# A change to a kernel

A Trainium2 kernel in Tile for eight cores. Each change is traced through the code before it is run; then its result is given, and at the end why.

## The inputs

From the reference program:

~~~python
D_MODEL = 1024
BATCH = 1
SEQ = 256
DEPTH = 2
DEC_BATCH = 1
DEC_SEQ = 256
PAST_LEN = 128
HEAD_DIM = 64
N_HEADS_A = 8
N_KV_A = 2
N_HEADS_B = 8
N_KV_B = 2
WIDTH_A = N_HEADS_A * HEAD_DIM
WIDTH_B = N_HEADS_B * HEAD_DIM
KVW_A = N_KV_A * HEAD_DIM
KVW_B = N_KV_B * HEAD_DIM
MIX_WIDTH = WIDTH_A + WIDTH_B
IN_WIDTH = WIDTH_A + 2 * KVW_A + WIDTH_B + 2 * KVW_B
Q_BLOCK = 128
BAND_BLOCK = 128
WINDOW = 128
ROPE_THETA = 10000.0
GRID_W = 64
D_FF = 2816
CONV_W = 3
D_PLE = 256
NORM_EPS = 1e-5
QK_EPS = 1e-6
ALPHA = (2 * DEPTH) ** 0.25
BETA = (8 * DEPTH) ** -0.25
kernel_name = 'hymba_axial_window_sink_encoder'
F32 = jnp.float32
_drawn_inputs = setup_float32
def setup_float32(seed: int = 0) -> dict:
    key = jax.random.key(0)
    ks = jax.random.split(key, 24)
    nrm = lambda k, shp, s: jax.random.normal(k, shp, F32) * s
    return {
        'x_prompt': nrm(ks[0], (BATCH, SEQ, D_MODEL), 1.0),
        'x_sample': nrm(ks[1], (DEC_BATCH, DEC_SEQ, D_MODEL), 1.0),
        'p_prompt': nrm(ks[2], (DEPTH, BATCH, SEQ, D_PLE), 1.0),
        'p_sample': nrm(ks[3], (DEPTH, DEC_BATCH, DEC_SEQ, D_PLE), 1.0),
        'ln0_g': 1.0 + nrm(ks[4], (D_MODEL,), 0.02),
        'ln0_b': nrm(ks[5], (D_MODEL,), 0.02),
        'w_in': nrm(ks[6], (DEPTH, D_MODEL, IN_WIDTH), D_MODEL ** -0.5),
        'q_norm': 1.0 + nrm(ks[7], (DEPTH, HEAD_DIM), 0.02),
        'k_norm': 1.0 + nrm(ks[8], (DEPTH, HEAD_DIM), 0.02),
        'sink': nrm(ks[9], (DEPTH, N_HEADS_B), 1.0),
        'out_norm_a': 1.0 + nrm(ks[10], (DEPTH, WIDTH_A), 0.02),
        'out_norm_b': 1.0 + nrm(ks[11], (DEPTH, WIDTH_B), 0.02),
        'w_out': nrm(ks[12], (DEPTH, MIX_WIDTH, D_MODEL), BETA * MIX_WIDTH ** -0.5),
        'ln1_g': 1.0 + nrm(ks[13], (DEPTH, D_MODEL), 0.02),
        'ln1_b': nrm(ks[14], (DEPTH, D_MODEL), 0.02),
        'w_up': nrm(ks[15], (DEPTH, D_MODEL, 2 * D_FF), D_MODEL ** -0.5),
        'conv_w': nrm(ks[16], (DEPTH, CONV_W, D_FF), CONV_W ** -0.5),
        'conv_b': nrm(ks[17], (DEPTH, D_FF), 0.01),
        'w_down': nrm(ks[18], (DEPTH, D_FF, D_MODEL), BETA * D_FF ** -0.5),
        'ln2_g': 1.0 + nrm(ks[19], (DEPTH, D_MODEL), 0.02),
        'ln2_b': nrm(ks[20], (DEPTH, D_MODEL), 0.02),
        'w_ple': nrm(ks[21], (DEPTH, D_PLE, D_MODEL), BETA * D_PLE ** -0.5),
        'w_ple_gate': nrm(ks[22], (DEPTH, D_MODEL, D_MODEL), D_MODEL ** -0.5),
        'b_ple_gate': nrm(ks[23], (DEPTH, D_MODEL), 0.01),
    }
def setup_float32(seed=0):
    import zlib
    import numpy as np
    out = dict(_drawn_inputs(seed))
    spreads = {}
    factors = {'q_norm': 8.0,
     'k_norm': 8.0,
     'sink': 8.0,
     'out_norm_a': 6.965,
     'out_norm_b': 7.031,
     'conv_b': 8.0,
     'b_ple_gate': 8.0}
    for name, (base, spread) in spreads.items():
        noise = np.random.default_rng([zlib.crc32(name.encode()), seed]).standard_normal(out[name].shape)
        drawn = base * np.exp(spread * noise) if base else spread * noise
        out[name] = __import__('jax').numpy.asarray(drawn.astype(out[name].dtype))
    for name, factor in factors.items():
        out[name] = (out[name] * factor).astype(out[name].dtype)
    return out
def setup_inputs():
    return {k: jnp.asarray(v).astype(jnp.bfloat16) for k, v in setup_float32(0).items()}
~~~

## The kernel

This version passes the check below. Parts that the changes do not touch are left out, as marked.

~~~python
import math
import numpy as np
import ml_dtypes
from concourse import mybir, bass
F32 = mybir.dt.float32
BF = mybir.dt.bfloat16
H = mybir.dt.float16
AF = mybir.ActivationFunctionType
ALU = mybir.AluOpType
ET = mybir.EngineType
D, S, FF = 1024, 256, 2816
FC = FF // 8
ALPHA = 4.0 ** 0.25
NEG = -1e30
EPS = 1e-5
QKE = 1e-6
ALL8 = ("core_a", "core_b", "hbm")
def input_shard_spec():
    return {
        "w_in": (None, None, "core_a"),
        "conv_w": (None, None, ALL8),
        "conv_b": (None, ALL8),
        "w_down": (None, ALL8, None),
    }
# ... lines 25 to 65 left out
def kernel(tc, ins, outs):
    nc = tc.nc
    PE, DVE, ACT, POOL, SP = nc.tensor, nc.vector, nc.scalar, nc.gpsimd, nc.sync
    t_fix, t_typ = _tables()
    d_fix = nc.inline_tensor(t_fix, name="c_fix")
    d_typ = nc.inline_tensor(t_typ, name="c_typ")
    def mm(out, l, r, start, stop):
        return PE.matmul(out, lhsT=l, rhs=r, start=start, stop=stop)
    with tc.tile_pool(name="const", bufs=1) as cp, tc.tile_pool(name="w", bufs=1) as wp, \
            tc.tile_pool(name="exch", bufs=1) as ep, tc.tile_pool(name="act", bufs=1) as ap, \
            tc.tile_pool(name="psum", bufs=8, space=bass.MemoryType.PSUM) as pp, \
            tc.manual_schedule(engines={ET.PE, ET.DVE, ET.Activation, ET.Pool}):
        def ps(shape, dt=F32):
            return pp.tile(shape, dt, name="ps", tag="ps")
        def T(shape, dt, name, bufs=1, tag=None):
            return ap.tile(shape, dt, name=name, bufs=bufs, tag=tag or name)
        def F1(shape, name):
            full = ap.tile([128, 512], F32, name=name, tag="f2k", bufs=7)
            return full[0:shape[0]]
        o_all = ep.tile([128, 8, 64], H, name="o_all")
        xt_all = [ep.tile([128, 2, 8, 4, 64], H, name=f"xt_all{i}") for i in range(2)]
        acc = ep.tile([128, 8, 512], H, name="acc")
        fin = [xt_all[0][:, i].bitcast(BF).rearrange("p r k t -> p r (k t)") for i in range(2)]
        x_tok = T([128, 4, 1024], BF, "x_tok", tag="b8b")
        xin = (ins["x_prompt"], ins["x_sample"])
        win = [wp.tile([128, 8, 256], BF, name=f"win{l}") for l in range(2)]
        wo_ = wp.tile([128, 8, 1024], BF, name="wo")
        wo = [wo_, wo_]
        whl = wp.tile([128, 8, 512], H, name="whl", tag="wd1")
        whi, wlo = whl[:, :, 0:256], whl[:, :, 256:512]
        wg = wp.tile([128, 8, 1024], BF, name="wg")
        wpl = wp.tile([128, 2, 1024], BF, name="wpl")
        wu = [wp.tile([128, 8, 2 * FC], BF, name="wu0"), None]
        wd = [wp.tile([128, 3, 1024], BF, name="wd0"), None]
# ... lines 100 to 102 left out
        fix = cp.tile([128, 641], F32, name="fix")
        rows0 = cp.tile([16, 128], BF, name="rows0")
# ... lines 105 to 111 left out
        identf, pair, npair = (fix[:, 257 + i * 128:257 + (i + 1) * 128] for i in range(3))
        chain = []
        depth = [5]
        def load(out, in_):
            i = SP.dma_start(out=out, in_=in_)
            if len(chain) >= depth[0]:
                tc.add_manual_dep(
                    i.ins, chain[-depth[0]].ins.name,
                    mybir.DependencyInfo(mybir.DependencyClass.Sync, mybir.DependencyReason.DATA),
                    reason="load pacing",
                )
            chain.append(i)
        def kview(name, l):
            return ins[name][l].rearrange("(k p) n -> p k n", p=128)
        def load_in(l, ld):
            w = kview("w_in", l)
            ld(win[l][:, :, 0:128], w[:, :, bass.ds(sub * 128, 128)])
            for j in range(2):
                ld(win[l][:, :, 128 + j * 64:192 + j * 64], w[:, :, bass.ds((sub // 2) * 64 + 512 + j * 128, 64)])
        def load_rows(t, name, l):
            w = kview(name, l)
            for i in range(w.shape[1]):
                load(t[:, i, :], w[:, i, :])
        def load_up(l):
            if l == 1:
                wu[1] = wp.tile([128, 8, 2 * FC], BF, name="wu1")
            w = kview("w_up", l)
            for c0, n in ((0, 176), (176, 176)):
                for gv in range(2):
                    load(wu[l][:, :, gv * FC + c0:gv * FC + c0 + n], w[:, :, bass.ds(pid * FC + gv * FF + c0, n)])
        def load_down(l):
            if l == 1:
                wd[1] = wp.tile([128, 3, 1024], BF, name="wd1", tag="wd1")
            for k in range(3):
                n = 128 if k < 2 else 96
                load(wd[l][0:n, k, :], ins["w_down"][l][k * 128:k * 128 + n, :])
        def load_gate(l):
            load_rows(wg, "w_ple_gate", l)
            load_rows(wpl, "w_ple", l)
        def plain(out, in_):
            SP.dma_start(out=out, in_=in_)
        def x_load(a):
            SP.dma_start(out=x_tok[:, a, :], in_=xin[a // 2][0, (a % 2) * 128:(a % 2) * 128 + 128, :])
# ... lines 155 to 157 left out
        tt = cp.tile([128, 528], F32, name="tt")
        SP.dma_start(out=tt[:], in_=d_typ[bass.ds(typ, 1)].rearrange("a p c -> (a p) c"))
        SP.dma_start(out=fix[:, 64:641], in_=d_fix[:, 64:641])
# ... lines 161 to 164 left out
        gqk = cp.tile([128, 2, 2, 64], BF, name="gqk")
# ... lines 166 to 168 left out
        snk = cp.tile([128, 2, 2], BF, name="snk")
        for l in range(2):
            SP.dma_start(out=snk[:, l, :], in_=ins["sink"][l:l + 1, bass.ds(sub * 2, 2)].to_broadcast([128, 2]))
        rows = cp.tile([80, 128], BF, name="rows")
        x_own2 = T([128, 2, 512], BF, "x_own2", 7, tag="f2k")
        vb = cp.tile([128, 10, 512], BF, name="vb")
        bg = cp.tile([2, 2, 512], BF, name="bg")
        crow = cp.tile([8, FC], BF, name="crow")
# ... lines 177 to 180 left out
        for s in range(2):
            for h in range(2):
                SP.dma_start(out=x_own2[h * 64:(h + 1) * 64, s, :], in_=xin[s][0, bass.ds(sub * 64, 64), h * 512:(h + 1) * 512])
        for i in range(0, 8, 2):
            load(wo_[:, i:i + 2, :], kview("w_out", 0)[:, i:i + 2, :])
        SP.dma_start(out=rows[64:72, :], in_=ins["out_norm_a"][:].rearrange("l (k p) -> (l k) p", p=128))
        SP.dma_start(out=rows[72:80, :], in_=ins["out_norm_b"][:].rearrange("l (k p) -> (l k) p", p=128))
        for i, nm in enumerate(("ln1_g", "ln1_b", "ln2_g", "ln2_b")):
            SP.dma_start(out=rows[i * 16:(i + 1) * 16, :], in_=ins[nm][:].rearrange("l (k p) -> (l k) p", p=128))
        SP.dma_start(out=bg[:], in_=ins["b_ple_gate"][:].rearrange("l (q f) -> q l f", q=2))
        for l in range(2):
            SP.dma_start(out=crow[l * 4:l * 4 + 3, :], in_=ins["conv_w"][l])
            SP.dma_start(out=crow[l * 4 + 3:l * 4 + 4, :], in_=ins["conv_b"][l:l + 1, :])
        for s, nm in enumerate(("p_prompt", "p_sample")):
            for l in range(2):
                SP.dma_start(out=p_in2[l * 64:l * 64 + 64, s, :], in_=ins[nm][l, 0, bass.ds(sub * 64, 64), :])
        load_up(0)
        load_gate(0)
        load_down(0)
        depth[0] = 2
        for i, nm in ((2, "ln1_g"), (4, "ln1_b"), (6, "ln2_g"), (8, "ln2_b")):
            for h in range(2):
                load(vb[h * 64:(h + 1) * 64, i:i + 2, :], ins[nm][:, h * 512:(h + 1) * 512].unsqueeze(0).to_broadcast([64, 2, 512]))
        load_in(1, load)
        nhalf = cp.tile([128, 6], F32, name="nhalf")
        DVE.memset(nhalf[:], -0.5)
        ACT.preload_act_table_set("exp_and_others")
        identb = cp.tile([128, 128], BF, name="identb")
        DVE.tensor_copy(identb[:], ident)
        t = ps([128, 16], BF)
        PE.transpose(t[:], rows0[:], identb[0:16, 0:16])
        gbT = cp.tile([128, 8, 2], BF, name="gbT")
        DVE.tensor_copy(gbT[:].rearrange("p k g -> p g k"), t[:].rearrange("p (g k) -> p g k", g=2))
        g0 = cp.tile([128, 8], F32, name="g0")
        DVE.tensor_copy(g0[:], t[:, 0:8])
        c12 = cp.tile([2, 256], F32, name="c12")
        gT = cp.tile([128, 80], F32, name="gT")
        tab = cp.tile([128, 2, 2, 2, 3, 64], F32, name="tab")
        gm = cp.tile([128, 2, 2, 2, 64], F32, name="gm")
        snf = cp.tile([128, 2, 2], F32, name="snf")
        ccol = cp.tile([128, 3, 8], F32, name="ccol")
        pT = cp.tile([128, 2, 128], BF, name="pT")
        nsnk = cp.tile([128, 2, 2], F32, name="nsnk")
        epsr = cp.tile([1, 130], F32, name="epsr")
# ... lines 225 to 227 left out
        def tables(l):
            for w in range(2):
                POOL.tensor_scalar(gm[:, l, w, 0, :], in0=gqk[:, l, w, :], scalar1=1.0, scalar2=isA, op0=ALU.subtract, op1=ALU.mult)
                POOL.tensor_scalar(gm[:, l, w, 0, :], in0=gm[:, l, w, 0, :], scalar1=1.0, scalar2=(1.0, 8.0)[w], op0=ALU.add, op1=ALU.mult)
                POOL.tensor_copy(
# ... lines 233 to 235 left out
                for c in range(2):
# ... lines 237 to 239 left out
                    POOL.tensor_tensor(o, in0=i0, in1=i1, op=ALU.mult)
        def make_gT():
            t = ps([128, 80], BF)
            PE.transpose(t[:], rows[:], identb[0:80, 0:80])
            ACT.activation(gT[:], t[:], AF.Copy)
        def consts_b():
# ... lines 246 to 251 left out
            DVE.tensor_scalar(p_in[:], in0=p_in2[:, 0, :], scalar1=isA, scalar2=None, op0=ALU.mult)
            DVE.scalar_tensor_tensor(p_in[:], in0=p_in2[:, 1, :], scalar=isB, in1=p_in[:], op0=ALU.mult, op1=ALU.add)
            t = ps([128, 2, 128], BF)
            for k in range(2):
                PE.transpose(t[:, k, :], p_in[:, k * 128:(k + 1) * 128], identb[:])
            ACT.activation(pT[:], t[:], AF.Copy)
        def warm(n):
            t = ps([128, 512])
            for _ in range(n):
                mm(t[:], ident, cb[:, 0:512], True, True)
        outs_all = [x[:] for x in (o_all, xt_all[0], xt_all[1], acc)]
        with tc.collective(replica_groups=[list(range(8))], shared_outs=outs_all, sems=20) as cc:
            def sem(l, i):
                return cc.sems[l * 9 + i]
            def stat_tile():
                t = ps([128, 2])
                mm(t[:], epsr[:, 0:128], epsr[:, 128:130], True, False)
                return t
            def half(dst, st, i, **kw):
                c = slice(i * 256, i * 256 + 256)
                DVE.scalar_tensor_tensor(dst[:, c], accum_out=st[:, i, 0:1], op1=ALU.add, **{k: (v[:, c] if k in ("in0", "in1") else v) for k, v in kw.items()})
                junk = T([128, 256], H, "junk", 2)
                ACT.activation(junk[:], dst[:, c], AF.Square, accum_out=st[:, i, 1:2])
            def normalise(h, st, t, xn, w=4):
                mm(t[:], npair, st[:, 0], False, False)
                mm(t[:], npair, st[:, 1], False, True)
                if w:
                    warm(w)
                va = T([128, 4], F32, "va")
                DVE.tensor_copy(va[:, 0:2], t[:])
                DVE.scalar_tensor_tensor(va[:, 2:3], in0=va[:, 0:1], scalar=va[:, 0:1], in1=va[:, 1:2], op0=ALU.mult, op1=ALU.add)
                DVE.tensor_scalar(va[:, 2:3], in0=va[:, 2:3], scalar1=-1.0, scalar2=EPS, op0=ALU.mult, op1=ALU.max)
                POOL.tensor_tensor(va[:, 3:4], in0=va[:, 2:3], in1=nhalf[:, 0:1], op=ALU.pow)
                DVE.tensor_scalar(xn[:], in0=h[:], scalar1=va[:, 0:1], scalar2=va[:, 3:4], op0=ALU.add, op1=ALU.mult)
            def gather(xn, gi, l, slot, sm):
                t = ps([128, 4, 128], H)
                xs = T([128, 2, 4, 64], H, "xs")
                dst = xt_all[slot]
                for c in range(4):
                    PE.transpose(t[:, c, :], xn[:, c * 128:(c + 1) * 128], ident)
                for pc, h in ((0, 0), (0, 1), (1, 0), (1, 1)):
                    for c in range(2):
                        kb = h * 4 + pc * 2 + c
                        gc, bc = (gT[:, i * 16 + l * 8 + kb:i * 16 + l * 8 + kb + 1] for i in (gi, gi + 1))
                        o, i = xs[:, pc, h * 2 + c, :], t[:, pc * 2 + c, h * 64:(h + 1) * 64]
                        if (pc, h) == (1, 1):
                            ACT.activation(o, i, AF.Identity, scale=gc, bias=bc)
                        else:
                            DVE.tensor_scalar(o, in0=i, scalar1=gc, scalar2=bc, op0=ALU.mult, op1=ALU.add)
                for pc in range(2):
                    cc.remote_dma_broadcast_einops(
                        dst[:, pc].rearrange("p r k t -> p r (k t)"), xs[:, pc].rearrange("p k t -> p (k t)"),
                        remote_sem=sm[pc], repeat="R p f -> S p R f")
                return xs
            def resid(xn, vi):
                xa = T([128, 512], F32, "xa")
                DVE.scalar_tensor_tensor(xa[:], in0=xn[:], scalar=ALPHA, in1=vb[:, vi, :], op0=ALU.mult, op1=ALU.mult)
                DVE.scalar_tensor_tensor(xa[:], in0=vb[:, vi + 2 if vi else 1, :], scalar=ALPHA, in1=xa[:], op0=ALU.mult, op1=ALU.add)
                return xa
            def arrived(slot, sm):
                for pc in range(2):
                    cc.wait_inc(sm[pc], 16, acquire=[xt_all[slot][:, pc]])
            KB = [((kb % 4) // 2, (kb // 4) * 2 + kb % 2) for kb in range(8)]
            KORD = [0, 1, 4, 5, 2, 3, 6, 7]
            xT = wp.tile([128, 8, 2, S], BF, name="xT", tag="wu1")
# ... lines 317 to 320 left out
            st3 = T([128, 4, 2], F32, "st3")
            row2 = T([128, 4, 128], F32, "row2", 7, tag="f2k")[0:2]
            ed = T([128, 2, 2, 3], F32, "ed")
            def intake(a):
                t = ps([128, 8, 128], BF)
                for k in range(8):
                    PE.transpose(t[:, k, :], x_tok[:, a, k * 128:(k + 1) * 128], identb[:])
                o = xT[:, :, a // 2, (a % 2) * 128:(a % 2) * 128 + 128]
                if a % 2 == 0:
                    ACT.activation(o, t[:], AF.Copy)
                else:
                    DVE.tensor_copy(o, t[:])
            def bnst(a):
                for j in range(2):
                    DVE.bn_stats(bn[:, a, j, :], x_tok[:, a, j * 512:(j + 1) * 512])
                DVE.bn_aggr(mv[:, a, :], bn[:, a].rearrange("p j n -> p (j n)"))
            def stats(s):
                m = mv[:, 2 * s:2 * s + 2, :]
                DVE.tensor_scalar(sd2[:, s], in0=m[:, :, 1], scalar1=EPS, scalar2=None, op0=ALU.add)
                POOL.tensor_tensor(rstd[:, s], in0=sd2[:, s], in1=nhalf[:, 0:2], op=ALU.pow)
                DVE.tensor_scalar(st3[:, 2 * s:2 * s + 2, 0], in0=m[:, :, 0], scalar1=-1.0, scalar2=None, op0=ALU.mult)
                DVE.tensor_tensor(ed[:, s], in0=e3, in1=sd2[:, s].unsqueeze(2).to_broadcast([128, 2, 3]), op=ALU.mult)
                DVE.tensor_tensor(st3[:, 2 * s:2 * s + 2, 1], in0=sd2[:, s], in1=rstd[:, s], op=ALU.mult)
            def stats_row(s):
                t = ps([2, 2, 128])
                for a in range(2):
                    mm(t[:, a, :], st3[:, 2 * s + a, :], identf, True, True)
                ACT.activation(row2[:, 2 * s:2 * s + 2, :], t[:], AF.Copy)
            pz = {}
            def proj0():
                for s in range(2):
                    pz[s] = ps([128, 2, 256])
                for w, n in ((whi, 256), (wlo, 192)):
                    for kb in range(8):
                        for s in range(2):
                            for a in range(2):
                                mm(pz[s][:, a, 0:n], xT[:, kb, s, a * 128:(a + 1) * 128], w[:, kb, 0:n], w is whi and kb == 0 and a == 0, w is wlo and kb == 7 and a == 1)
                        if w is whi and kb == 7:
                            stats_row(0)
                            stats_row(1)
                        if w is wlo and kb == 5:
                            proj0b(0)
                            proj0b(1)
            def proj0b(s):
                for a in range(2):
                    mm(pz[s][:, a, :], row2[:, 2 * s + a, :], c12[:], False, False)
            def proj1(s):
                t = pz[s] = ps([128, 2, 256])
                for a in range(2):
                    for i, kb in enumerate(KORD):
                        pc, c = KB[kb]
                        r0 = 4 * s + 2 * a
                        for r in range(2):
                            mm(t[r * 64:(r + 1) * 64, a, :], xt_all[1][:, pc, r0 + r, c, :], win[1][:, kb, :], i == 0, i == 7)
            intake(0)
            bnst(0)
            intake(1)
            bnst(1)
            intake(2)
            intake(3)
            sq3 = F1([128, 512], "sq3").bitcast(H)
            a3 = T([128, 2], F32, "a3")
            ACT.activation(sq3, x_tok[:, 3, :], AF.Square, scale=1.0 / 32, accum_out=a3[:, 1:2])
            sq4 = F1([128, 512], "sq4").bitcast(H)
            ACT.activation(sq4, x_tok[:, 3, :], AF.Identity, scale=1.0 / 1024, accum_out=mv[:, 3, 0:1])
            bnst(2)
            stats(0)
            DVE.scalar_tensor_tensor(mv[:, 3, 1:2], in0=mv[:, 3, 0:1], scalar=mv[:, 3, 0:1], in1=a3[:, 1:2], op0=ALU.mult, op1=ALU.subtract)
            DVE.tensor_scalar(mv[:, 3, 1:2], in0=mv[:, 3, 1:2], scalar1=-1.0, scalar2=0.0, op0=ALU.mult, op1=ALU.max)
            stats(1)
            tables(0)
            POOL.tensor_scalar(snf[:], in0=snk[:], scalar1=isB, scalar2=negA, op0=ALU.mult, op1=ALU.add)
            POOL.tensor_scalar(nsnk[:], in0=snf[:], scalar1=-1.0, scalar2=None, op0=ALU.mult)
            for kb in range(8):
                ACT.activation(whi[:, kb, :], win[0][:, kb, :], AF.Copy, scale=g0[:, kb:kb + 1])
                DVE.scalar_tensor_tensor(wlo[:, kb, :], in0=win[0][:, kb, :], scalar=g0[:, kb:kb + 1], in1=whi[:, kb, :], op0=ALU.mult, op1=ALU.subtract)
            t = ps([2, 256])
            for kb in range(8):
                mm(t[:], gbT[:, kb, :], win[0][:, kb, :], kb == 0, kb == 7)
            ACT.activation(c12[0:2, :], t[:], AF.Copy)
            proj0()
            st = T([128, 2, 2], F32, "st")
            h0 = F1([128, 512], "h0")
            h0b = F1([128, 512], "h0b")
            xn0 = T([128, 512], F32, "xn0", 7, tag="f2k")
            DVE.tensor_scalar(h0b[:], in0=x_own2[:, 1, :], scalar1=isB, scalar2=None, op0=ALU.mult)
            tst = stat_tile()
            for i in range(2):
                half(h0, st, i, in0=x_own2[:, 0, :], scalar=isA, in1=h0b, op0=ALU.mult)
            st_0, h_0 = st, h0
            xa = None
            for l in range(2):
                qkT = T([128, 2, 2, S], H, "qkT")
                v_sb = T([128, 2, 2, 64], H, "v_sb")
                t1s, rss, sqs = {}, {}, {}
                pairs = "p a (i two) -> p a i two"
                def rope_a(s):
                    z = pz[s]
                    sq = T([128, 2, 192], F32, "sq", 2)
                    ACT.activation(sq[:], z[:, :, 0:192], AF.Square)
                    sqs[s] = sq
                def rope_a2(s):
                    z, sq = pz[s], sqs[s]
                    ss = T([128, 2, 3], F32, "ss", 2)
                    DVE.tensor_reduce(out=ss[:], in_=sq[:].rearrange("p a (h d) -> p a h d", h=3), axis=mybir.AxisListType.X, op=ALU.add)
                    DVE.scalar_tensor_tensor(ss[:], in0=ss[:], scalar=isA, in1=ed[:, s] if l == 0 else e3, op0=ALU.mult, op1=ALU.add)
                    rs = rss[s] = T([128, 2, 3], F32, "rs", 2)
                    POOL.tensor_tensor(rs[:].rearrange("p a h -> p (a h)"), in0=ss[:].rearrange("p a h -> p (a h)"), in1=nhalf[:, 0:6], op=ALU.pow)
                    t1 = t1s[s] = T([128, 2, 192], F32, "t1", 2)
                    DVE.tensor_tensor(t1[:], in0=z[:, :, 0:192], in1=tab[:, l, 0].rearrange("p a h d -> p a (h d)"), op=ALU.mult)
                def v_out(s):
                    for a in range(2):
                        ACT.activation(v_sb[:, s, a, :], pz[s][:, a, 192:256], AF.Copy, scale=rstd[:, s, a:a + 1] if l == 0 else 1.0)
                def rope_b(s):
                    z, t1 = pz[s], t1s[s]
                    t2 = T([128, 2, 192], F32, "t2")
                    DVE.tensor_tensor(
                        t2[:].rearrange(pairs, two=2), in0=z[:, :, 0:192].rearrange(pairs, two=2)[:, :, :, ::-1],
                        in1=tab[:, l, 1].rearrange("p a h (i two) -> p a (h i) two", two=2), op=ALU.mult)
                    DVE.tensor_tensor(t1[:], in0=t1[:], in1=t2[:], op=ALU.add)
                def rope_c(s):
                    t1, rs = t1s[s], rss[s]
                    qkr = T([128, 2, 4, 64], H, "qkr", 2)
                    t1v = t1[:].rearrange("p a (h d) -> p a h d", h=3)
                    DVE.tensor_tensor(
                        qkr[:, :, 0:2, :], in0=t1v[:, :, 0:2, :],
                        in1=rs[:, :, 0:2].unsqueeze(3).to_broadcast([128, 2, 2, 64]), op=ALU.mult)
                    DVE.tensor_tensor(
                        qkr[:, :, 2:4, :], in0=t1v[:, :, 2:3, :].to_broadcast([128, 2, 2, 64]),
                        in1=rs[:, :, 2:3].unsqueeze(3).to_broadcast([128, 2, 2, 64]), op=ALU.mult)
                    t = ps([128, 2, 2, 128], H)
                    for j in range(2):
                        for a in range(2):
                            PE.transpose(t[:, j, a, :], qkr[:, a, 2 * j:2 * j + 2, :].rearrange("p h d -> p (h d)"), ident)
                    o = qkT[:, :, s, :].rearrange("p j (a t) -> p j a t", a=2)
                    if s == 0:
                        ACT.activation(o, t[:], AF.Copy)
                    else:
                        DVE.tensor_copy(o, t[:])
                o_send = T([128, 8, 64], H, "o_send")
                scp, Ps, dens, ess, nms, PTs = {}, {}, {}, {}, {}, {}
                def masks(s):
                    for j in range(2):
                        scp[s, j] = ps([128, 2, S])
                        mm(scp[s, j][:], identb[:], mask, True, False)
                def scores(s):
                    for j in range(2):
                        for a in range(2):
                            mm(scp[s, j][:, a, :], qkT[j * 64:(j + 1) * 64, 0, s, a * 128:(a + 1) * 128], qkT[j * 64:(j + 1) * 64, 1, s, :], False, a == 1)
                def rowmax(s, j):
                    mx = T([128, 2], F32, "mx", 4)
                    DVE.tensor_reduce(out=mx[:], in_=scp[s, j][:], axis=mybir.AxisListType.X, op=ALU.max)
                    nms[s, j] = T([128, 2], F32, "nmx", 4)
                    DVE.tensor_scalar(nms[s, j][:], in0=mx[:], scalar1=-1.0, scalar2=nsnk[:, l, j:j + 1], op0=ALU.mult, op1=ALU.min)
                def expo(s, j):
                    P = Ps[s, j] = T([128, 2, S], H, "P", 4)
                    den = dens[s, j] = T([128, 2], F32, "den", 4)
                    es = ess[s, j] = T([128, 2], F32, "es", 4)
                    for a in range(2):
                        ACT.activation(P[:, a, :], scp[s, j][:, a, :], AF.Exp, bias=nms[s, j][:, a:a + 1], accum_out=den[:, a:a + 1])
                    ACT.activation(es[:], nms[s, j][:], AF.Exp, bias=snf[:, l, j:j + 1])
                def norm_p(s, j):
                    P, den, es = Ps[s, j], dens[s, j], ess[s, j]
                    DVE.tensor_tensor(den[:], in0=den[:], in1=es[:], op=ALU.add)
                    DVE.reciprocal(den[:], den[:])
                    for a in range(2):
                        DVE.tensor_scalar(P[:, a, :], in0=P[:, a, :], scalar1=den[:, a:a + 1], scalar2=None, op0=ALU.mult)
                def ptr(s, j):
                    P = Ps[s, j]
                    t = ps([128, 2, 2, 128], H)
                    for k in range(2):
                        for a in range(2):
                            PE.transpose(t[:, k, a, :], P[:, a, k * 128:(k + 1) * 128], ident)
                    PTs[s, j] = T([128, 2, 2, 128], H, "PT", 4)
                    DVE.tensor_copy(PTs[s, j][:], t[:])
                pos = {}
                def pv(s, j):
                    if j == 0:
                        pos[s] = ps([128, 256])
                    po = pos[s]
                    for k in range(2):
                        mm(po[j * 64:(j + 1) * 64, :], v_sb[:, s, k, :], PTs[s, j][:, k, :, :].rearrange("p a t -> p (a t)"), k == 0, k == 1)
                    if j == 1:
                        ACT.activation(o_send[:, s * 4:s * 4 + 4, :].rearrange("p r t -> p (r t)"), po[:], AF.Copy)
                if l == 1:
                    proj1(0)
                    proj1(1)
                masks(0)
                masks(1)
                rope_a(0)
                rope_a2(0)
                rope_a(1)
                rope_b(0)
                v_out(0)
                rope_c(0)
                scores(0)
                rope_a2(1)
                v_out(1)
                rowmax(0, 0)
                expo(0, 0)
                rowmax(0, 1)
                expo(0, 1)
                rope_b(1)
                rope_c(1)
                scores(1)
                norm_p(0, 0)
                ptr(0, 0)
                rowmax(1, 0)
                expo(1, 0)
                norm_p(0, 1)
                ptr(0, 1)
                pv(0, 0)
                rowmax(1, 1)
                expo(1, 1)
                pv(0, 1)
                if l == 0:
                    make_gT()
                    normalise(h_0, st_0, tst, xn0, 0)
                norm_p(1, 0)
                ptr(1, 0)
                pv(1, 0)
                norm_p(1, 1)
                ptr(1, 1)
                pv(1, 1)
                cc.remote_dma_broadcast_einops(o_all[:], o_send[:], remote_sem=sem(l, 0), rearrange="R p S f -> S p R f")
                if l == 0:
                    xa = resid(xn0, 0)
                warm(5)
                cc.wait_inc(sem(l, 0), 16, acquire=[o_all[:]])
                sqo = T([128, 8, 64], H, "sqo")
# ... lines 551 to 553 left out
                for ab in range(2):
                    DVE.tensor_tensor(og[:, ab * 4:ab * 4 + 4, :], in0=o_all[:, ab * 4:ab * 4 + 4, :],
                                      in1=gsl[:, ab, :].unsqueeze(2).to_broadcast([128, 4, 64]), op=ALU.mult)
                pm = [ps([128, 512]) for _ in range(2)]
                pr = ps([128, 2])
                def oproj(ab):
                    for k in range(4):
                        kb = ab * 4 + k
                        for h in range(2):
                            mm(pm[ab][h * 64:(h + 1) * 64, :], og[:, kb, :], wo[l][:, kb, h * 512:(h + 1) * 512], k == 0, k == 3)
                oproj(0)
                for ab in range(2):
                    for k in range(4):
                        for h in range(2):
                            mm(pr[h * 64:(h + 1) * 64, ab:ab + 1], sqo[:, ab * 4 + k, :], o512, k == 0, k == 3)
                oproj(1)
                rr = T([128, 2], F32, "rr")
                DVE.tensor_scalar(rr[:], in0=pr[:], scalar1=EPS, scalar2=None, op0=ALU.add)
                POOL.tensor_tensor(rr[:], in0=rr[:], in1=nhalf[:, 0:2], op=ALU.pow)
                h1 = T([128, 512], F32, "h1")
                st = T([128, 2, 2], F32, "st")
                tst = stat_tile()
                warm(3)
                DVE.scalar_tensor_tensor(xa[:], in0=pm[0][:], scalar=rr[:, 0:1], in1=xa[:], op0=ALU.mult, op1=ALU.add)
                for i in range(2):
                    half(h1, st, i, in0=pm[1], scalar=rr[:, 1:2], in1=xa, op0=ALU.mult)
                xn = T([128, 512], H, "xn")
                normalise(h1, st, tst, xn)
                sm = (sem(l, 1), sem(l, 2))
                xs = gather(xn, 0, l, 0, sm)
                if l == 0:
                    consts_b()
                xa = resid(xn, 2 + l)
                arrived(0, sm)
                if l == 0:
                    load_up(1)
                    load_rows(wo[1], "w_out", 1)
                pg = ps([128, 512])
                for h in range(2):
                    mm(pg[h * 64:(h + 1) * 64, :], sel[:, h * 64:(h + 1) * 64], bg[:, l, :], True, False)
                for kb in KORD:
                    pc, c = KB[kb]
                    for h in range(2):
                        mm(pg[h * 64:(h + 1) * 64, :], xs[:, pc, c, :], wg[:, kb, h * 512:(h + 1) * 512], False, kb == 7)
                pl = ps([128, 512])
                for k in range(2):
                    for h in range(2):
# ... lines 601 to 610 left out
                def up(ft, gv):
                    n = 128 if ft < 2 else 96
                    pt = pts[ft, gv] = ps([128, 2, S])
                    for i, kb in enumerate(KORD):
                        pc, c = KB[kb]
                        mm(pt[:n].rearrange("p s (r t) -> p (s r) t", r=4), wu[l][:, kb, gv * FC + ft * 128:gv * FC + ft * 128 + n], xt_all[0][:, pc, :, c, :], i == 0, i == 7)
                def cA(ft):
                    n = 128 if ft < 2 else 96
                    a = aa[ft] = F1([n, 512], "a")
                    ACT.activation(a.rearrange("p (s t) -> p s t", s=2), pts[ft, 0][:n], AF.Identity, scale=ccol[0:n, ft, l * 4 + 1:l * 4 + 2], bias=ccol[0:n, ft, l * 4 + 3:l * 4 + 4])
                def cC(ft):
                    n = 128 if ft < 2 else 96
                    g = pts[ft, 0][:n]
                    a3 = aa[ft].rearrange("p (s t) -> p s t", s=2)
                    DVE.scalar_tensor_tensor(a3[:, :, 1:S], in0=g[:, :, 0:S - 1], scalar=ccol[0:n, ft, l * 4:l * 4 + 1], in1=a3[:, :, 1:S], op0=ALU.mult, op1=ALU.add)
                    DVE.scalar_tensor_tensor(a3[:, :, 0:S - 1], in0=g[:, :, 1:S], scalar=ccol[0:n, ft, l * 4 + 2:l * 4 + 3], in1=a3[:, :, 0:S - 1], op0=ALU.mult, op1=ALU.add)
                def cS(ft):
                    n = 128 if ft < 2 else 96
                    w_ = ww[ft] = F1([n, 512], "w_")
                    ACT.activation(w_, aa[ft], AF.Square, scale=math.sqrt(0.044715))
                def cM(ft):
                    DVE.scalar_tensor_tensor(ww[ft], in0=ww[ft], scalar=1.0, in1=aa[ft], op0=ALU.add, op1=ALU.mult)
                def cT(ft):
                    ACT.activation(ww[ft], ww[ft], AF.Tanh, scale=math.sqrt(2.0 / math.pi))
                def cH(ft):
                    DVE.tensor_scalar(ww[ft], in0=ww[ft], scalar1=1.0, scalar2=0.5, op0=ALU.add, op1=ALU.mult)
                    POOL.tensor_tensor(aa[ft], in0=aa[ft], in1=ww[ft], op=ALU.mult)
                def cU(ft):
                    n = 128 if ft < 2 else 96
                    DVE.tensor_tensor(u[:n, ft, :], in0=aa[ft], in1=pts[ft, 1][:n].rearrange("p s t -> p (s t)"), op=ALU.mult)
# ... lines 641 to 646 left out
                for i0 in (0, 2):
# ... lines 648 to 651 left out
                    for ft, i, hf in order:
                        n = 128 if ft < 2 else 96
                        if ft == 0:
                            pd[i, hf] = ps([128, 512])
                        mm(pd[i, hf][:], u[:n, ft, i::4], wd[l][:n, ft, hf * 512:(hf + 1) * 512], ft == 0, ft == 2)
                    for i in (i0, i0 + 1):
                        ACT.activation(part[:, i, 0:512], pd[i, 0][:], AF.Copy)
                        DVE.tensor_copy(part[:, i, 512:1024], pd[i, 1][:])
                        cc.remote_dma_broadcast_einops(
# ... lines 661 to 663 left out
                if l == 0:
                    tables(1)
                warm(8)
                for i in range(4):
                    cc.wait_inc(sem(l, 3 + i), 16, acquire=[acc[:]])
                if l == 0:
                    load_down(1)
                t = ps([128, 512])
                for r in range(8):
                    mm(t[:], place, acc[:, r, :], r == 0, r == 7)
                h2 = T([128, 512], F32, "h1")
                st = T([128, 2, 2], F32, "st")
                tst = stat_tile()
                warm(3)
                for i in range(2):
                    half(h2, st, i, in0=t, scalar=1.0, in1=xb, op0=ALU.mult)
                xn = T([128, 512], H, "xn") if l == 0 else T([128, 512], F32, "xnf", 7, tag="f2k")
                normalise(h2, st, tst, xn)
                sm = (sem(l, 7), sem(l, 8))
                if l == 0:
                    gather(xn, 2, 0, 1, sm)
                    warm(8)
                    xa = resid(xn, 6)
                    arrived(1, sm)
                else:
                    xf = T([128, 512], BF, "xf")
                    for pc in range(2):
                        c = slice(pc * 256, pc * 256 + 256)
                        DVE.tensor_tensor(xn[:, c], in0=xn[:, c], in1=vb[:, 7, c], op=ALU.mult)
                        DVE.tensor_tensor(xf[:, c], in0=xn[:, c], in1=vb[:, 9, c], op=ALU.add)
                        cc.remote_dma_broadcast_einops(fin[pc], xf[:, c], remote_sem=sm[pc], repeat="R p f -> S p R f")
                    for pc in range(2):
                        cc.wait_inc(sm[pc], 16, acquire=[fin[pc]])
            for pc in range(2):
                for h in range(2):
                    for s in range(2):
                        (SP if s else ACT).dma_start(
                            out=outs[s][0, :, h * 512 + pc * 256:h * 512 + pc * 256 + 256].rearrange("(r j) f -> j r f", r=4),
                            in_=fin[pc][h * 64:(h + 1) * 64, s * 4:s * 4 + 4, :],
                        )
~~~

## The check

Each version is built for the chip and then run in the instruction-level simulator with its race detector on. The run must end, and the outputs must be finite and agree with the reference within bounds. A version can fail by a data race, a semaphore race, a deadlock, NaN or inf, wrong values, a read of memory that it has not written, or a refusal by the build. The simulator fills memory that was never written with NaN and refuses most reads of bytes that still belong to an earlier tile. Tile gives a tile its slot at its first write; tiles of one tag take their slots in the order in which the code first writes them, while other ready work may be reordered; a deadlock over slots is found when the kernel is built. The race detector takes semaphore waits and drains, with what follows from them, as order. Queue order serves between TensorE's matmuls and transposes, except in the row-tile case below; on another engine it does not order a compute instruction's write after an earlier compute instruction's read, whatever the distance. It also counts as data races, when nothing orders them, two engines on one PSUM bank and 32-partition quadrant, reads included; two matmuls from different row tiles of one tiling mode into one bank and quadrant; and two Pool instructions in which different Q7 cores both read or both write the same 16 partitions, the cores being counted from each operand's start partition. A wait on an engine's compute instruction covers its earlier compute instructions. Most reads of SBUF or PSUM bytes last written under another tensor's name are refused, padding included.

## Change 1, to the kernel above

~~~diff
--- before.py
+++ after.py
@@ -204,6 +204,8 @@
         load_in(1, load)
         nhalf = cp.tile([128, 6], F32, name="nhalf")
         DVE.memset(nhalf[:], -0.5)
+        mcol = cp.tile([128, 1], BF, name="mcol")
+        DVE.memset(mcol[:], 1.0 / 1024)
         ACT.preload_act_table_set("exp_and_others")
         identb = cp.tile([128, 128], BF, name="identb")
         DVE.tensor_copy(identb[:], ident)
@@ -272,17 +274,20 @@
                 DVE.scalar_tensor_tensor(dst[:, c], accum_out=st[:, i, 0:1], op1=ALU.add, **{k: (v[:, c] if k in ("in0", "in1") else v) for k, v in kw.items()})
                 junk = T([128, 256], H, "junk", 2)
                 ACT.activation(junk[:], dst[:, c], AF.Square, accum_out=st[:, i, 1:2])
-            def normalise(h, st, t, xn, w=4):
-                mm(t[:], npair, st[:, 0], False, False)
-                mm(t[:], npair, st[:, 1], False, True)
+            def normalise(h, st, t, xn, w=4, sums=True):
+                if sums:
+                    mm(t[:], npair, st[:, 0], False, False)
+                    mm(t[:], npair, st[:, 1], False, True)
                 if w:
                     warm(w)
                 va = T([128, 4], F32, "va")
-                DVE.tensor_copy(va[:, 0:2], t[:])
-                DVE.scalar_tensor_tensor(va[:, 2:3], in0=va[:, 0:1], scalar=va[:, 0:1], in1=va[:, 1:2], op0=ALU.mult, op1=ALU.add)
+                DVE.tensor_copy(va[:, 0:1], t[:, 0:1])
+                DVE.scalar_tensor_tensor(va[:, 2:3], in0=t[:, 0:1], scalar=t[:, 0:1], in1=t[:, 1:2], op0=ALU.mult, op1=ALU.add)
                 DVE.tensor_scalar(va[:, 2:3], in0=va[:, 2:3], scalar1=-1.0, scalar2=EPS, op0=ALU.mult, op1=ALU.max)
                 POOL.tensor_tensor(va[:, 3:4], in0=va[:, 2:3], in1=nhalf[:, 0:1], op=ALU.pow)
-                DVE.tensor_scalar(xn[:], in0=h[:], scalar1=va[:, 0:1], scalar2=va[:, 3:4], op0=ALU.add, op1=ALU.mult)
+                for i in range(2):
+                    c = slice(i * 256, i * 256 + 256)
+                    DVE.tensor_scalar(xn[:, c], in0=h[:, c], scalar1=va[:, 0:1], scalar2=va[:, 3:4], op0=ALU.add, op1=ALU.mult)
             def gather(xn, gi, l, slot, sm):
                 t = ps([128, 4, 128], H)
                 xs = T([128, 2, 4, 64], H, "xs")
@@ -340,6 +345,7 @@
                 POOL.tensor_tensor(rstd[:, s], in0=sd2[:, s], in1=nhalf[:, 0:2], op=ALU.pow)
                 DVE.tensor_scalar(st3[:, 2 * s:2 * s + 2, 0], in0=m[:, :, 0], scalar1=-1.0, scalar2=None, op0=ALU.mult)
                 DVE.tensor_tensor(ed[:, s], in0=e3, in1=sd2[:, s].unsqueeze(2).to_broadcast([128, 2, 3]), op=ALU.mult)
+            def stats_b(s):
                 DVE.tensor_tensor(st3[:, 2 * s:2 * s + 2, 1], in0=sd2[:, s], in1=rstd[:, s], op=ALU.mult)
             def stats_row(s):
                 t = ps([2, 2, 128])
@@ -359,6 +365,8 @@
                             stats_row(0)
                             stats_row(1)
                         if w is wlo and kb == 5:
+                            mm(tst[:], npair, st[:, 0], False, False)
+                            mm(tst[:], npair, st[:, 1], False, True)
                             proj0b(0)
                             proj0b(1)
             def proj0b(s):
@@ -381,10 +389,12 @@
             sq3 = F1([128, 512], "sq3").bitcast(H)
             a3 = T([128, 2], F32, "a3")
             ACT.activation(sq3, x_tok[:, 3, :], AF.Square, scale=1.0 / 32, accum_out=a3[:, 1:2])
-            sq4 = F1([128, 512], "sq4").bitcast(H)
-            ACT.activation(sq4, x_tok[:, 3, :], AF.Identity, scale=1.0 / 1024, accum_out=mv[:, 3, 0:1])
+            tmu = ps([128, 2])
+            for kb in range(8):
+                mm(tmu[:, 0:1], xT[:, kb, 1, 128:256], mcol[:], kb == 0, kb == 7)
             bnst(2)
             stats(0)
+            DVE.tensor_copy(mv[:, 3, 0:1], tmu[:, 0:1])
             DVE.scalar_tensor_tensor(mv[:, 3, 1:2], in0=mv[:, 3, 0:1], scalar=mv[:, 3, 0:1], in1=a3[:, 1:2], op0=ALU.mult, op1=ALU.subtract)
             DVE.tensor_scalar(mv[:, 3, 1:2], in0=mv[:, 3, 1:2], scalar1=-1.0, scalar2=0.0, op0=ALU.mult, op1=ALU.max)
             stats(1)
@@ -393,12 +403,13 @@
             POOL.tensor_scalar(nsnk[:], in0=snf[:], scalar1=-1.0, scalar2=None, op0=ALU.mult)
             for kb in range(8):
                 ACT.activation(whi[:, kb, :], win[0][:, kb, :], AF.Copy, scale=g0[:, kb:kb + 1])
+                if kb in (2, 4):
+                    stats_b(kb // 2 - 1)
                 DVE.scalar_tensor_tensor(wlo[:, kb, :], in0=win[0][:, kb, :], scalar=g0[:, kb:kb + 1], in1=whi[:, kb, :], op0=ALU.mult, op1=ALU.subtract)
             t = ps([2, 256])
             for kb in range(8):
                 mm(t[:], gbT[:, kb, :], win[0][:, kb, :], kb == 0, kb == 7)
             ACT.activation(c12[0:2, :], t[:], AF.Copy)
-            proj0()
             st = T([128, 2, 2], F32, "st")
             h0 = F1([128, 512], "h0")
             h0b = F1([128, 512], "h0b")
@@ -407,12 +418,14 @@
             tst = stat_tile()
             for i in range(2):
                 half(h0, st, i, in0=x_own2[:, 0, :], scalar=isA, in1=h0b, op0=ALU.mult)
-            st_0, h_0 = st, h0
+            proj0()
+            make_gT()
+            normalise(h0, st, tst, xn0, 0, False)
             xa = None
             for l in range(2):
                 qkT = T([128, 2, 2, S], H, "qkT")
                 v_sb = T([128, 2, 2, 64], H, "v_sb")
-                t1s, rss, sqs = {}, {}, {}
+                t1s, rss, sqs, qks = {}, {}, {}, {}
                 pairs = "p a (i two) -> p a i two"
                 def rope_a(s):
                     z = pz[s]
@@ -426,6 +439,8 @@
                     DVE.scalar_tensor_tensor(ss[:], in0=ss[:], scalar=isA, in1=ed[:, s] if l == 0 else e3, op0=ALU.mult, op1=ALU.add)
                     rs = rss[s] = T([128, 2, 3], F32, "rs", 2)
                     POOL.tensor_tensor(rs[:].rearrange("p a h -> p (a h)"), in0=ss[:].rearrange("p a h -> p (a h)"), in1=nhalf[:, 0:6], op=ALU.pow)
+                def rope_t1(s):
+                    z = pz[s]
                     t1 = t1s[s] = T([128, 2, 192], F32, "t1", 2)
                     DVE.tensor_tensor(t1[:], in0=z[:, :, 0:192], in1=tab[:, l, 0].rearrange("p a h d -> p a (h d)"), op=ALU.mult)
                 def v_out(s):
@@ -437,10 +452,10 @@
                     DVE.tensor_tensor(
                         t2[:].rearrange(pairs, two=2), in0=z[:, :, 0:192].rearrange(pairs, two=2)[:, :, :, ::-1],
                         in1=tab[:, l, 1].rearrange("p a h (i two) -> p a (h i) two", two=2), op=ALU.mult)
-                    DVE.tensor_tensor(t1[:], in0=t1[:], in1=t2[:], op=ALU.add)
+                    (DVE if s == 0 else POOL).tensor_tensor(t1[:], in0=t1[:], in1=t2[:], op=ALU.add)
                 def rope_c(s):
                     t1, rs = t1s[s], rss[s]
-                    qkr = T([128, 2, 4, 64], H, "qkr", 2)
+                    qkr = qks[s] = T([128, 2, 4, 64], H, "qkr", 2)
                     t1v = t1[:].rearrange("p a (h d) -> p a h d", h=3)
                     DVE.tensor_tensor(
                         qkr[:, :, 0:2, :], in0=t1v[:, :, 0:2, :],
@@ -448,6 +463,8 @@
                     DVE.tensor_tensor(
                         qkr[:, :, 2:4, :], in0=t1v[:, :, 2:3, :].to_broadcast([128, 2, 2, 64]),
                         in1=rs[:, :, 2:3].unsqueeze(3).to_broadcast([128, 2, 2, 64]), op=ALU.mult)
+                def rope_d(s):
+                    qkr = qks[s]
                     t = ps([128, 2, 2, 128], H)
                     for j in range(2):
                         for a in range(2):
@@ -492,7 +509,10 @@
                         for a in range(2):
                             PE.transpose(t[:, k, a, :], P[:, a, k * 128:(k + 1) * 128], ident)
                     PTs[s, j] = T([128, 2, 2, 128], H, "PT", 4)
-                    DVE.tensor_copy(PTs[s, j][:], t[:])
+                    if s == 0 or j == 1:
+                        ACT.activation(PTs[s, j][:], t[:], AF.Copy)
+                    else:
+                        DVE.tensor_copy(PTs[s, j][:], t[:])
                 pos = {}
                 def pv(s, j):
                     if j == 0:
@@ -508,39 +528,45 @@
                 masks(0)
                 masks(1)
                 rope_a(0)
+                rope_a(1)
                 rope_a2(0)
-                rope_a(1)
+                rope_t1(0)
+                rope_a2(1)
                 rope_b(0)
                 v_out(0)
                 rope_c(0)
+                rope_d(0)
+                v_out(1)
                 scores(0)
-                rope_a2(1)
-                v_out(1)
+                rope_t1(1)
+                rope_b(1)
+                warm(2)
                 rowmax(0, 0)
                 expo(0, 0)
                 rowmax(0, 1)
                 expo(0, 1)
-                rope_b(1)
                 rope_c(1)
+                norm_p(0, 0)
+                rope_d(1)
                 scores(1)
-                norm_p(0, 0)
                 ptr(0, 0)
+                warm(2)
+                norm_p(0, 1)
                 rowmax(1, 0)
                 expo(1, 0)
-                norm_p(0, 1)
                 ptr(0, 1)
                 pv(0, 0)
+                warm(2)
                 rowmax(1, 1)
                 expo(1, 1)
                 pv(0, 1)
-                if l == 0:
-                    make_gT()
-                    normalise(h_0, st_0, tst, xn0, 0)
                 norm_p(1, 0)
                 ptr(1, 0)
+                warm(2)
+                norm_p(1, 1)
                 pv(1, 0)
-                norm_p(1, 1)
                 ptr(1, 1)
+                warm(1)
                 pv(1, 1)
                 cc.remote_dma_broadcast_einops(o_all[:], o_send[:], remote_sem=sem(l, 0), rearrange="R p S f -> S p R f")
                 if l == 0:
@@ -573,7 +599,7 @@
                 h1 = T([128, 512], F32, "h1")
                 st = T([128, 2, 2], F32, "st")
                 tst = stat_tile()
-                warm(3)
+                warm(6)
                 DVE.scalar_tensor_tensor(xa[:], in0=pm[0][:], scalar=rr[:, 0:1], in1=xa[:], op0=ALU.mult, op1=ALU.add)
                 for i in range(2):
                     half(h1, st, i, in0=pm[1], scalar=rr[:, 1:2], in1=xa, op0=ALU.mult)
@@ -674,10 +700,10 @@
                 h2 = T([128, 512], F32, "h1")
                 st = T([128, 2, 2], F32, "st")
                 tst = stat_tile()
-                warm(3)
+                warm(5)
                 for i in range(2):
                     half(h2, st, i, in0=t, scalar=1.0, in1=xb, op0=ALU.mult)
-                xn = T([128, 512], H, "xn") if l == 0 else T([128, 512], F32, "xnf", 7, tag="f2k")
+                xn = T([128, 512], H, "xn")
                 normalise(h2, st, tst, xn)
                 sm = (sem(l, 7), sem(l, 8))
                 if l == 0:
@@ -694,10 +720,9 @@
                         cc.remote_dma_broadcast_einops(fin[pc], xf[:, c], remote_sem=sm[pc], repeat="R p f -> S p R f")
                     for pc in range(2):
                         cc.wait_inc(sm[pc], 16, acquire=[fin[pc]])
-            for pc in range(2):
-                for h in range(2):
-                    for s in range(2):
-                        (SP if s else ACT).dma_start(
-                            out=outs[s][0, :, h * 512 + pc * 256:h * 512 + pc * 256 + 256].rearrange("(r j) f -> j r f", r=4),
-                            in_=fin[pc][h * 64:(h + 1) * 64, s * 4:s * 4 + 4, :],
-                        )
+                        for h in range(2):
+                            for s in range(2):
+                                (SP if s else ACT).dma_start(
+                                    out=outs[s][0, :, h * 512 + pc * 256:h * 512 + pc * 256 + 256].rearrange("(r j) f -> j r f", r=4),
+                                    in_=fin[pc][h * 64:(h + 1) * 64, s * 4:s * 4 + 4, :],
+                                )
~~~

### Trace

1. Hunks in order.
 - `mcol`: new [128, 1] BF const, DVE memset to 1/1024.
 - `normalise`: new flag `sums`; copies only `va[:, 0:1]`; the variance instruction reads `t` in PSUM; `xn` is written in two 256-column halves.
 - `stats` is split: `stats_b` writes `st3[..., 1]`.
 - `proj0`: two matmuls into `tst` at wlo, kb 5.
 - `sq4` is dropped (tag f2k); `tmu` is added (tag ps), eight matmuls, then a DVE copy into `mv[:, 3, 0:1]`.
 - The wlo loop calls `stats_b` at kb 2 and 4.
 - `proj0`, `make_gT` and the first `normalise` now follow `half` and precede the layer loop.
 - Rope is split into `rope_t1` and `rope_d`; the add for s = 1 goes to Pool.
 - `ptr`: three of four copies go to ACT. The attention order changes and warms are added.
 - The last `xn` becomes fp16 under tag xn.
 - The output DMAs move inside the per-pc wait loop.

2. `tmu`: `mm(tmu[:, 0:1], xT[:, kb, 1, 128:256], mcol[:], kb == 0, kb == 7)`. Does this give the mean of `x_tok` chunk 3? `intake(3)` writes `xT[:, :, 1, 128:256]`, since 3 // 2 = 1 and 3 % 2 = 1. kb 0 starts, kb 3 adds, kb 7 stops: 1024 products with 1/1024, which is exact in bf16. `mcol` is written by the memset far earlier. Only column 0 is read, and it is written. The copy into `mv[:, 3, 0:1]` precedes the instruction that squares it, so the replaced ACT accumulator has a full substitute. `a3[:, 1:2]` still comes from `sq3`.

3. `stats_b`: kb 2 gives 2 // 2 - 1 = 0, kb 4 gives 1. Both columns of `st3` are therefore written before `stats_row(0)` and `stats_row(1)`, which run inside `proj0` after the whole wlo loop was traced. `rstd` comes from Pool in `stats(s)`, traced earlier. Nothing reads `st3[..., 1]` between.

4. `proj0` names `st` and `tst`, which are variables of the enclosing function. Are they bound? `st = T(...)` and `tst = stat_tile()` now stand above the `proj0()` call, and it is called once, before the loop rebinds them. `half` for i = 0, 1 fills all four columns of `st` before the matmuls read them. `tst` was opened by the `epsr` matmul with start True; the two `npair` matmuls add, the second with stop. `normalise(..., 0, False)` skips the sums, so each is added once. The `pz` groups lie in other tiles, hence other banks, so their has_written bits are not disturbed. `epsr` is filled on left-out lines (225 to 227 are not shown); `stat_tile` was already called before the layer loop.

5. PSUM slots, eight of tag ps. During `proj0` the live ones are `tst`, `pz[0]`, `pz[1]`, two row tiles and perhaps the c12 tile: six. After it, `make_gT` takes one and gives it back through ACT. At the masks: two `pz` and four `scp`, six; `rope_d(0)` makes seven; `warm(2)` eight, with `pz[0]` released by `rope_b(0)` and `v_out(0)` traced before it. Later `rope_d(1)` follows `expo(0, 1)`, the last reader of `scp[0, *]`. Then `scp[1, *]`, the rope tile, two `ptr` tiles, one `pos` and a warm make at most seven. No request waits for a reader written below it, so no cycle forms.

6. ACT and DVE order around `ptr`. The ACT copy of (0, 0) precedes `expo(1, 0)` in the code; that needs `scores(1)`, which PE runs before `ptr(0, 0)`. `norm_p(0, 1)` needs `expo(0, 1)`, traced earlier. `pv(1, 0)` after `norm_p(1, 1)` only shifts DVE work. Every producer stands above its consumer on the in-order engines.

7. f2k has seven slots: before the layer loop, first writes among the visible tiles go `x_own2`, `sq3`, `h0b`, `h0`, `row2`, `xn0`, six. `t1`, `sq`, `ss`, `rs` and `qkr` each have two buffers for s = 0, 1. `t2` has one: `rope_b(1)` on DVE overwrites it after the DVE add of s = 0, and layer 1 overwrites it after Pool's read; Tile tracks both and places the wait. Pool reads and writes `t1` and reads `t2`, all in SBUF on 128 partitions from 0, so no core touches another's partitions.

8. `normalise`, variance: `in0=t[:, 0:1], scalar=t[:, 0:1], in1=t[:, 1:2]`. Is each operand legal? `t` is a PSUM tile from `stat_tile`, so both tensor inputs are in PSUM. The Trainium skill's PSUM page says that a VectorE instruction may take at most one tensor input from PSUM, that pointer scalars are not counted, and that with two the chip reads the second as zeros and reports no error. On silicon `in1` would be 0: `va[:, 2:3]` becomes mean², times -1 is at most 0, `max` gives EPS, and the power gives 316 in place of about 1/std. Every normalisation would be wrong. The rule is stated for the chip; whether the build or the simulator carries it, the skill does not say, though "no error" speaks against a refusal. If it is not carried, the arithmetic equals the old one, as `va[:, 0:2]` was a plain fp32 copy of `t`. This stays open.

9. Last `xn` in fp16: tag xn has one slot, whose earlier tile was read by `gather` and `resid`, both above. Normalised values of a few units times `vb[:, 7, c]` stay far inside fp16 range; rounding is finer than the bf16 result `xf`. The f2k tile it replaces has no other reader.

10. Output DMAs: for pc = 0 `cc.wait_inc(sm[0], 16, acquire=[fin[0]])` precedes the four DMAs of `fin[0]`; then `sm[1]` and `fin[1]`. `fin[0]` and `fin[1]` are disjoint slices of `xt_all[0]`, so the late arrival of half 1 touches nothing that the first DMAs read. Both broadcasts are issued in the loop above the waits, so no core waits before sending. Increments and wait counts are unchanged.

11. Weighing. Order, slots, semaphores, first writes and index arithmetic close on printed lines. The one serious point is step 8: two PSUM tensor inputs in `normalise`. A simulator that models the zeros would yield wrong values, and a build that knows the limit would refuse. Otherwise the values equal the old ones, rounding aside. The riskiest new access that closes is `st` inside `proj0`, closed by the `half` loop now above the call. The forecast is a narrow pass, with step 8 as the main danger.

Verdict before the run: it passes the check (chance of passing: 52 in 100).

### Result

The version was refused by the build.

~~~text
ValueError: I-456: both tensor inputs of this Vector instruction are in PSUM, and the engine takes the second as zeros. Copy one of them to SBUF first
I-456 was traced at kernel.py:327
~~~

## Trying a fix

Step 8 found this fault. I-456 names the variance instruction of `normalise`: `in0=t[:, 0:1]` and `in1=t[:, 1:2]` are its two PSUM tensor inputs, and the build does carry the rule that the step left open. A repair can supply one from SBUF; `va[:, 1:2]` is free for `in1`.

~~~diff
--- before.py
+++ after.py
@@ -282,6 +282,6 @@
                     warm(w)
                 va = T([128, 4], F32, "va")
-                DVE.tensor_copy(va[:, 0:1], t[:, 0:1])
-                DVE.scalar_tensor_tensor(va[:, 2:3], in0=t[:, 0:1], scalar=t[:, 0:1], in1=t[:, 1:2], op0=ALU.mult, op1=ALU.add)
+                DVE.tensor_copy(va[:, 0:2], t[:])
+                DVE.scalar_tensor_tensor(va[:, 2:3], in0=t[:, 0:1], scalar=t[:, 0:1], in1=va[:, 1:2], op0=ALU.mult, op1=ALU.add)
                 DVE.tensor_scalar(va[:, 2:3], in0=va[:, 2:3], scalar1=-1.0, scalar2=EPS, op0=ALU.mult, op1=ALU.max)
                 POOL.tensor_tensor(va[:, 3:4], in0=va[:, 2:3], in1=nhalf[:, 0:1], op=ALU.pow)
~~~

The copy fills both columns of `va`, so the variance instruction keeps one PSUM tensor input, `in0`; its pointer scalar is not counted. Values equal those of the old form, and no tile or slot is added. Tile must order the copy before the read of `va[:, 1:2]`, as it did before. The remaining risk is a second fault hidden by the refusal, in the new attention order or in left-out lines. Chance of passing: 82 in 100.

The patched version passed the check.

The run confirms the cause: with `in1` read from `va[:, 1:2]` the build accepts the version and the whole check passes, though the patched version was not run on a chip. The patch cures the fault and leaves `in0` and `scalar` in PSUM. It gives up the one-column copy. Taking `in0` and `scalar` from `va[:, 0:1]` and leaving `in1` in PSUM is another place to mend.

## Why change 1 failed

The deciding rule is the one on the Trainium skill's PSUM page: a VectorE instruction may take at most one tensor input from PSUM, and pointer scalars do not count. The build enforces it. Before the change, `DVE.tensor_copy(va[:, 0:2], t[:])` put both columns in SBUF and the variance line read only `va`, so no tensor input of that instruction lay in PSUM.

On a chip. The build refuses this version, so no program exists and nothing reaches a chip.

The trace in hindsight. Step 8 found the line and the rule, then went wrong at its close: "though "no error" speaks against a refusal" and "This stays open". It took the statement that the chip reports no error as evidence about the build, although the check lists a refusal by the build as its own kind of failure. Step 11 then forecast "a narrow pass" with a stated rule broken on a printed line.

The line `tc.tile_pool(name="psum", ...)`, `stat_tile` and the two tensor operands settled the placement before the run, so the violated limit should have decided the forecast as a failure. The order of first writes in step 7 holds: `row2` is written by `stats_row` inside `proj0`, which now runs after `half` has written `h0`. The patched version keeps the rest of the change and passed, so the refusal hid no second fault that the check finds.

To carry over. When a change drops a copy out of PSUM and lets a VectorE instruction read the PSUM tile directly, count that instruction's tensor inputs in PSUM, leaving out pointer scalars. Outside the `MATCH_VALUE_LOAD` pairs, whose inputs the page also leaves out, two break a stated limit and should be forecast as a build refusal, as happened here; a chip's silence about a fault says nothing about the build.
